# A change to a kernel

A Trainium2 kernel in raw Bass. Each change is traced through the code before it is run; then its result is given, and at the end why.

## The inputs

From the reference program:

~~~python
D_MODEL = 1024
BATCH = 1
SEQ = 1024
DEPTH = 1
DN_HEADS = 8
DN_HEAD_DIM = 128
DN_WIDTH = DN_HEADS * DN_HEAD_DIM
CONV_K = 4
CHUNK = 64
S5_WIDTH = D_MODEL // 2
S5_GROUP = 16
S5_GROUPS = S5_WIDTH // S5_GROUP
S5_STATE = 64
EPS = 1e-6
IN_COLS = 4 * DN_WIDTH + 2 * DN_HEADS + 2 * S5_WIDTH + 2 * D_MODEL
kernel_name = 'hybrid_deltanet_s5_adaln_block'
_drawn_inputs = setup_inputs
def setup_inputs(seed: int = 0) -> dict:
    key = jax.random.key(seed)
    ks = jax.random.split(key, 24)
    nrm = jax.random.normal
    L_, D_ = DEPTH, D_MODEL
    dt_dn = jnp.exp(jax.random.uniform(ks[4], (L_, DN_HEADS), minval=np.log(1e-3), maxval=np.log(1e-1)))
    lam_re = -0.5 + 0.01 * nrm(ks[8], (L_, S5_GROUPS, S5_STATE))
    lam_im = jnp.broadcast_to(np.pi * jnp.arange(S5_STATE, dtype=jnp.float32), (L_, S5_GROUPS, S5_STATE))
    return {
        'x': nrm(ks[0], (BATCH, SEQ, D_)),
        'c': nrm(ks[1], (BATCH, D_)),
        'w_ada': nrm(ks[2], (L_, D_, 3 * D_)) * (0.5 * D_ ** -0.5),
        'b_ada': 0.01 * nrm(ks[3], (L_, 3 * D_)),
        'w_in': nrm(ks[5], (L_, D_, IN_COLS)) * D_ ** -0.5,
        'dn_conv_w': nrm(ks[6], (L_, CONV_K, 3 * DN_WIDTH)) * CONV_K ** -0.5,
        'dn_a_log': jnp.log(jax.random.uniform(ks[7], (L_, DN_HEADS), minval=1.0, maxval=16.0)),
        'dn_dt_bias': dt_dn + jnp.log(-jnp.expm1(-dt_dn)),
        'dn_norm_w': 1.0 + 0.02 * nrm(ks[9], (L_, DN_HEAD_DIM)),
        'w_proj_a': nrm(ks[10], (L_, DN_WIDTH, D_)) * DN_WIDTH ** -0.5,
        's5_lambda_re': lam_re,
        's5_lambda_im': lam_im,
        's5_log_dt': jax.random.uniform(ks[11], (L_, S5_GROUPS), minval=np.log(1e-3), maxval=np.log(1e-1)),
        's5_b_re': nrm(ks[12], (L_, S5_GROUPS, S5_STATE, S5_GROUP)) * (2 * S5_GROUP) ** -0.5,
        's5_b_im': nrm(ks[13], (L_, S5_GROUPS, S5_STATE, S5_GROUP)) * (2 * S5_GROUP) ** -0.5,
        's5_c_re': nrm(ks[14], (L_, S5_GROUPS, S5_GROUP, S5_STATE)) * S5_STATE ** -0.5,
        's5_c_im': nrm(ks[15], (L_, S5_GROUPS, S5_GROUP, S5_STATE)) * S5_STATE ** -0.5,
        's5_d': nrm(ks[16], (L_, S5_WIDTH)),
        's5_glu_w': nrm(ks[17], (L_, S5_WIDTH, S5_WIDTH)) * S5_WIDTH ** -0.5,
        's5_glu_b': 0.01 * nrm(ks[18], (L_, S5_WIDTH)),
        'w_proj_b': nrm(ks[19], (L_, S5_WIDTH, D_)) * S5_WIDTH ** -0.5,
        'w_out': nrm(ks[20], (L_, D_, D_)) * D_ ** -0.5,
        'final_norm_w': 1.0 + 0.02 * nrm(ks[21], (D_,)),
    }
def setup_inputs(seed=0):
    import zlib
    import numpy as np
    out = dict(_drawn_inputs(seed))
    spreads = {}
    factors = {'b_ada': 8.0,
     'dn_norm_w': 22.071,
     's5_lambda_re': 64.0,
     's5_lambda_im': 43.816,
     's5_log_dt': 54.088,
     's5_b_re': 54.088,
     's5_b_im': 62.424,
     's5_c_re': 54.032,
     's5_c_im': 60.472,
     's5_glu_b': 64.0,
     'final_norm_w': 7.864,
     's5_glu_w': 3.725}
    for name, (base, spread) in spreads.items():
        noise = np.random.default_rng([zlib.crc32(name.encode()), seed]).standard_normal(out[name].shape)
        drawn = base * np.exp(spread * noise) if base else spread * noise
        out[name] = __import__('jax').numpy.asarray(drawn.astype(out[name].dtype))
    for name, factor in factors.items():
        out[name] = (out[name] * factor).astype(out[name].dtype)
    return out
~~~

## The kernel

This version passes the check below. Parts that the changes do not touch are left out, as marked.

~~~python
from contextlib import ExitStack
import concourse.bass as bass
from concourse import mybir
P = 128
D = 1024
T = 1024
HEADS, HD = 8, 128
KT = D // P
NT = T // P
HALF = T // 2
CONV_K = 4
S5W, GROUPS, GI, PS = 512, 32, 16, 64
CT = S5W // P
CG = P // GI
STEP = 8
NCH = T // STEP
EPS = 1e-6
NQ = 2
GT = NT // NQ
# ... lines 20 to 34 left out
def build_program(nc, a, out, oz_dram, yg_dram, mg_dram):
    ctx = ExitStack()
    with ctx:
        def sb_in(c):
            return lambda name, shape, dt=F32: c.enter_context(nc.sbuf_tensor(name, shape, dt))
        def sem(name):
            return ctx.enter_context(nc.semaphore(name))
# ... lines 42 to 47 left out
        pair = [ctx.enter_context(nc.psum_tensor(f"pair{n}", [P, 2, HALF], F32)) for n in range(2)]
        work = ctx.enter_context(nc.psum_tensor("work", [P, 4, 512], F32))
        ident = cst[:, IDENT, :]
# ... lines 51 to 53 left out
        w_used = sem("w_used")
        def load_w(sp, base, it=0, per=0, width=D, src=None):
# ... lines 56 to 61 left out
        def split_hi(act, base, it=0, per=0, width=D):
            act.wait_ge(w_landed[base % 2], it * (8 * per) + 16 * (base // 2 + 1))
            if base >= 2:
                act.wait_ge(w_used, it * per + (base - 1))
            act.activation(wH[:, base % 2, 0:width], raw[:, base % 2, 0:width], ACT.Copy).then_inc(w_hi, 1)
        def split_lo(pool, base, it=0, per=0, width=D):
            pool.wait_ge(w_hi, it * per + (base + 1))
            pool.tensor_tensor(wL[:, base % 2, 0:width], raw[:, base % 2, 0:width],
                               wH[:, base % 2, 0:width].bitcast(F32), ALU.subtract).then_inc(w_lo, 1)
# ... lines 71 to 78 left out
        with ExitStack() as c1:
# ... lines 80 to 95 left out
            with nc.Block() as block:
# ... lines 97 to 108 left out
                def _(act):
# ... lines 110 to 117 left out
                    for u in range(2 * KT):
                        k, n = u // 2, u % 2
                        act.wait_ge(hf_done, u + 1)
                        act.activation(hH[:, k, n * HALF:(n + 1) * HALF], hf[:, u % 4, :], ACT.Copy).then_inc(hH_done, 1)
# ... lines 122 to 154 left out
                def _(pe):
                    pe.wait_ge(c_in, 16)
                    for m in range(2):
# ... lines 158 to 163 left out
                        if m == 0:
                            pe.wait_ge(ada_done, 1)
                            pe.sem_inc(ada_used, 1)
                    pe.wait_ge(k_in, 16)
                    pe.wait_ge(xn_done, NT)
                    for u in range(2 * KT):
# ... lines 170 to 172 left out
                        for j in range(GT):
                            tr = pe.transpose(pair[u // 2 % 2][:, u % 2, j * P:(j + 1) * P],
                                              x[:, n * GT + j, k * P:(k + 1) * P], ident)
                        tr.then_inc(h_full, 1)
# ... lines 177 to 179 left out
        with ExitStack() as c2:
# ... lines 181 to 193 left out
            with nc.Block() as block:
# ... lines 195 to 206 left out
                def _(pe):
# ... lines 208 to 213 left out
                    mm.then_inc(w_used, 1)
                    pe.wait_ge(ba_copied, 1)
                    for n in range(NT):
                        tr = pe.transpose(work[:, 0, n * 16:(n + 1) * 16], baT[:, n * P:(n + 1) * P], cst[0:16, IDENT, 0:16])
                    tr.then_inc(ba_t, 1)
                    pe.wait_ge(col_dve, 3)
                    gg = g[:, :, :].rearrange("p h n -> p (h n)")
                    pe.matmul(work[:, 1, 0:64], cst[:, LE, :], gg, start=True, stop=True)
                    pe.matmul(work[:, 1, 64:128], cst[:, GT_, :], gg, start=True, stop=True)
                    pe.matmul(work[:, 1, 128:192], cst[:, ONES, :], gg, start=True, stop=True).then_inc(col_pe, 1)
                @block.scalar
                def _(act):
                    split_hi(act, 0)
                    split_hi(act, 1)
                    act.wait_ge(w_used, 1)
                    act.activation(baT[:, :], pair[0][0:16, :, :].rearrange("p a b -> p (a b)"), ACT.Copy).then_inc(ba_copied, 1)
                    split_hi(act, 2)
# ... lines 231 to 240 left out
                    act.activation(ex3[:, :, :].rearrange("p a b -> p (a b)"), work[:, 1, 0:192], ACT.Exp).then_inc(col_act, 1)
                @block.vector
                def _(dve):
                    dve.wait_ge(ba_t, 1)
                    dve.tensor_copy(ba[:, :, :].rearrange("p n c -> p (n c)"), work[:, 0, 0:16 * NT]).then_inc(ba_nat, 1)
# ... lines 246 to 270 left out
        gy = gsb("gy", [P, CT, T])
        with ExitStack() as c3:
            s3 = sb_in(c3)
            s5p = s3("s5p", [P, 3, GROUPS])
            s5b = s3("s5b", [P, 2, GROUPS, GI])
            s5c = s3("s5c", [P, 2, GROUPS, GI])
            s5d = s3("s5d", [P, CT])
            q = s3("q", [P, 14, GROUPS])
            are = s3("are", [P, STEP + 1, GROUPS])
            aim = s3("aim", [P, STEP + 1, GROUPS])
            pw = s3("pw", [P, 2, 4, GROUPS])
            ua = s3("ua", [P, STEP, GROUPS])
            va = s3("va", [P, STEP, GROUPS])
            ca = s3("ca", [P, STEP + 1, GROUPS])
            cb = s3("cb", [P, STEP + 1, GROUPS])
            bbst = s3("bbst", [P, GROUPS, GI])
            bbs = s3("bbs", [P, CG, GI])
            pt9 = s3("pt9", [P, CG, STEP + 1, GI])
            mg8 = s3("mg8", [P, CG])
            dsk = s3("dsk", [P, 1])
            rot = s3("rot", [P, 4, CG])
            uT = s3("uT", [P, T])
            un = s3("un", [P, CG, STEP, GI])
            ug = s3("ug", [P, CG, NCH])
            dg = s3("dg", [P, CG, P])
            w1 = s3("w1", [P, CG, P])
            w2 = s3("w2", [P, CG, P])
            p1 = s3("p1", [P, CG, STEP + 1, GI])
            p2 = s3("p2", [P, CG, STEP, GI])
            ctab = s3("ctab", [P, CG, NCH])
            stab = s3("stab", [P, CG, NCH])
            yin = s3("yin", [P, CG, NCH])
# ... lines 303 to 309 stand in the diff
            s5_in = sem("s5_in")
            par = sem("par")
            par_act = sem("par_act")
            bb_done = sem("bb_done")
            w_done, w_t, w12_done = sem("s5_w_done"), sem("s5_w_t"), sem("s5_w12_done")
            p_done, tab = sem("s5_p_done"), sem("s5_tab")
            uT_done, u_t, un_done, u_tt, ug_done = (sem(n) for n in ("uT_done", "u_t", "un_done", "u_tt", "ug_done"))
            s_full, state = sem("s_full"), sem("s5_state")
            z_act, z_dve = sem("z_act"), sem("z_dve")
# ... lines 319 to 325 stand in the diff
            with nc.Block() as block:
                @block.sync
                def _(sp):
                    for dst, n in ((s5p, "s5p"), (s5b, "s5b"), (s5c, "s5c"), (s5d, "s5d")):
                        ap = dst[tuple([slice(None)] * len(a[n].shape))]
                        sp.dma_start(ap, a[n]).then_inc(s5_in, 16)
                    sp.sem_inc(pz_stored, 16)
                    with sp.Fori(0, CT) as i:
# ... lines 334 to 340 stand in the diff
                        load_w(sp, 5, i, 2)
                        sp.wait_ge(pz_done, i + 1)
                        sp.dma_start(yg_dram[i], zs).then_inc(pz_stored, 16)
# ... lines 344 to 361 stand in the diff
                        tr.then_inc(u_t, 1)
                        pe.wait_ge(un_done, i * 2 + 2)
                        pe.wait_ge(w12_done, i * 6 + 6)
                        for gr in range(CG):
                            tr = pe.transpose(work[:, gr // 4, gr % 4 * P:(gr % 4 + 1) * P],
                                              un[:, gr, :, :].rearrange("p j i -> p (j i)"), ident)
                        tr.then_inc(u_tt, 1)
                        pe.wait_ge(p_done, i * 7 + 7)
                        for gr in range(CG):
                            mm = pe.matmul(work[0:GI, 2 + gr // 4, gr % 4 * P:(gr % 4 + 1) * P], bbs[:, gr, :],
# ... lines 372 to 377 stand in the diff
                        mm.then_inc(s_full, 1)
                        pe.wait_ge(w_lo, i * 2 + 3)
                        for n in range(2):
                            for k in range(KT):
                                mm = product3(pe, work[:, n, :], wH[:, 0, k * P:(k + 1) * P], wL[:, 0, k * P:(k + 1) * P],
                                              hH[:, k, n * HALF:(n + 1) * HALF], hL[:, k, n * HALF:(n + 1) * HALF], k == 0, k == KT - 1)
                        mm.then_inc(w_used, 1)
                        pe.wait_ge(dg_in, i * (16 * STEP) + 16 * STEP)
                        pe.wait_ge(state, i * 13 + 13)
                        for gr in range(CG):
                            dst = pair[0][:, gr // 4, gr % 4 * P:(gr % 4 + 1) * P]
                            pe.matmul(dst, ug[:, gr, :], dg[:, gr, :], start=True, stop=False)
# ... lines 390 to 401 stand in the diff
                    act.activation(Q(DTT), s5p[:, 2, :], ACT.Exp).then_inc(par_act, 1)
                    act.wait_ge(par, 11)
                    act.activation(Q(MAG), Q(LDT), ACT.Exp).then_inc(par_act, 1)
# ... lines 405 to 411 stand in the diff
                            act.activation(w1[:, 4 * n:4 * n + 4, :], src, ACT.Copy).then_inc(w12_done, 1)
                        for n in range(2):
# ... lines 414 to 423 stand in the diff
                        act.wait_ge(u_tt, i + 1)
                        for n in range(2):
                            act.activation(ug[:, 4 * n:4 * n + 4, :], work[:, n, :].rearrange("p (g c) -> p g c", g=4), ACT.Copy).then_inc(ug_done, 1)
                        act.wait_ge(k_full, i + 1)
# ... lines 428 to 443 stand in the diff
                    pool.wait_ge(par, 30)
                    pool.wait_ge(s5_in, 64)
                    br, bi = s5b[:, 0, :, :], s5b[:, 1, :, :]
                    fr = Q(T_A).unsqueeze(2).to_broadcast([P, GROUPS, GI])
                    fi = Q(T_B).unsqueeze(2).to_broadcast([P, GROUPS, GI])
                    pf = pt9[:, :, :, :].rearrange("p g k i -> p (g k i)")
                    r_, i_ = (pf[:, n * 512:(n + 1) * 512].rearrange("p (g i) -> p g i", i=GI) for n in range(2))
                    n = [0]
                    def link(ins):
                        n[0] += 1
                        ins.then_inc(bb_done, 1)
                        pool.wait_ge(bb_done, n[0])
                    link(pool.tensor_tensor(bbst[:, :, :], fi, bi, ALU.mult))
                    link(pool.tensor_tensor(r_, fr, br, ALU.mult))
                    link(pool.tensor_tensor(r_, r_, bbst[:, :, :], ALU.subtract))
                    link(pool.tensor_tensor(i_, fr, bi, ALU.mult))
                    link(pool.tensor_tensor(bbst[:, :, :], fi, br, ALU.mult))
                    link(pool.tensor_tensor(s5b[:, 1, :, :], i_, bbst[:, :, :], ALU.add))
                    link(pool.tensor_copy(s5b[:, 0, :, :], r_))
# ... lines 463 to 469 stand in the diff
                        A = lambda t, k0, k1: t[:, k0:k1, g8].rearrange("p k g -> p g k").unsqueeze(3).to_broadcast([P, CG, k1 - k0, GI])
                        C = lambda t, n: t.to_broadcast([P, CG, n, GI])
                        t9 = pt9[:, :, :, :]
                        t8 = pt9[:, :, 0:STEP, :]
                        m = [0]
                        def step(ins):
                            m[0] += 1
                            ins.then_inc(p_done, 1)
                            pool.wait_ge(p_done, i * 7 + m[0])
                        step(pool.tensor_tensor(p1[:, :, :, :], C(cre, STEP + 1), A(ca, 0, STEP + 1), ALU.mult))
                        step(pool.tensor_tensor(t9, C(cim, STEP + 1), A(cb, 0, STEP + 1), ALU.mult))
                        step(pool.tensor_tensor(p1[:, :, :, :], p1[:, :, :, :], t9, ALU.add))
                        step(pool.tensor_tensor(p2[:, :, :, :], C(cre, STEP), A(cb, 1, STEP + 1), ALU.mult))
# ... lines 483 to 494 stand in the diff
                    def link(ins):
                        n[0] += 1
                        ins.then_inc(par, 1)
                        dve.wait_ge(par, n[0])
                    tt = dve.tensor_tensor
# ... lines 500 to 513 left out
                    assert n[0] == 11
# ... lines 515 to 534 left out
                    assert n[0] == 30
# ... lines 536 to 549 left out
                        link(tt(x1, si, br, ALU.mult))
                        link(tt(aim[:, m + 1:2 * m + 1, :], x0, x1, ALU.add))
                    lo_, hi_ = slice(0, PS), slice(PS, P)
                    for dst, rows, src, sgn in ((ua, lo_, are, 1.0), (ua, hi_, aim, 1.0), (va, lo_, aim, -1.0), (va, hi_, are, 1.0),
                                                (ca, lo_, are, 1.0), (ca, hi_, aim, -1.0), (cb, lo_, aim, -1.0), (cb, hi_, are, -1.0)):
                        m = dst.shape[1]
                        link(dve.tensor_scalar(dst[rows, :, :], src[rows, 0:m, :], sgn, None, ALU.mult))
                    link(dve.memset(t1[:, :, 0:1], 0.0))
# ... lines 558 to 578 stand in the diff
                        step(dve.tensor_copy(rot[:, 1, :], q[:, SN, g8]))
                        step(dve.tensor_copy(ctab[:, :, 1:2], rot[:, 0, :].unsqueeze(2)))
                        step(dve.tensor_copy(stab[:, :, 1:2], rot[:, 1, :].unsqueeze(2)))
                        step(dve.tensor_copy(mg8[:, :], q[:, MG8, g8]))
                        step(dve.tensor_copy(dsk[:, :], s5d[:, bass.ds(i, 1)]))
                        k = 2
                        while k < NCH:
                            step(tt(rot[:, 2, :], rot[:, 0, :], rot[:, 0, :], ALU.mult))
                            step(tt(rot[:, 3, :], rot[:, 1, :], rot[:, 1, :], ALU.mult))
                            step(dve.scalar_tensor_tensor(rot[:, 1, :], rot[:, 0, :], 2.0, rot[:, 1, :], ALU.mult, ALU.mult))
                            step(tt(rot[:, 0, :], rot[:, 2, :], rot[:, 3, :], ALU.subtract))
                            cr = rot[:, 0, :].unsqueeze(2).to_broadcast([P, CG, k])
                            sr = rot[:, 1, :].unsqueeze(2).to_broadcast([P, CG, k])
                            x0, x1 = tmp[:, :, 0:k], yin[:, :, 0:k]
                            if k == 2:
                                dve.wait_ge(pz_stored, i * 16 + 16)
                            step(tt(x0, ctab[:, :, 0:k], cr, ALU.mult))
                            step(tt(x1, stab[:, :, 0:k], sr, ALU.mult))
                            step(tt(ctab[:, :, k:2 * k], x0, x1, ALU.subtract))
                            step(tt(x0, ctab[:, :, 0:k], sr, ALU.mult))
                            step(tt(x1, stab[:, :, 0:k], cr, ALU.mult))
                            step(tt(stab[:, :, k:2 * k], x0, x1, ALU.add))
                            k *= 2
                        assert m[0] == NTAB, m[0]
                        dve.wait_ge(w_t, i + 1)
                        dve.memset(dg[:, :, :], 0.0).then_inc(dg_zero, 1)
                        dve.wait_ge(s_full, i + 1)
                        m8 = lambda pp: pp[:, :, :].rearrange("p a (g c) -> p (a g) c", g=4)
                        tt(yin[:, :, :], m8(pair[1]), ctab[:, :, :], ALU.mult).then_inc(state, 1)
                        tt(tmp[:, :, :], m8(pair[0]), stab[:, :, :], ALU.mult).then_inc(state, 1)
                        dve.wait_ge(state, i * 13 + 2)
                        tt(yin[:, :, :], yin[:, :, :], tmp[:, :, :], ALU.add).then_inc(state, 1)
                        dve.wait_ge(state, i * 13 + 3)
                        for gr in range(CG):
                            dve.tensor_tensor_scan(tmp[:, gr, :], mg8[:, gr:gr + 1].to_broadcast([P, NCH]), yin[:, gr, :], 0.0,
                                                   ALU.mult, ALU.add).then_inc(state, 1)
                        dve.wait_ge(state, i * 13 + 11)
                        tt(t1[:, :, 1:NCH + 1], tmp[:, :, :], ctab[:, :, :], ALU.mult).then_inc(state, 1)
# ... lines 617 to 632 stand in the diff
            gH = s4("gH", [P, CT, T], F32R)
            gL = s4("gL", [P, CT, T], F32R)
            tg = s4("tg", [P, 2, T])
            glub = s4("glub", [P, CT])
            pz_in, gb_in, gH_done, gL_done, hb_done = sem("pz_in"), sem("gb_in"), sem("gH_done"), sem("gL_done"), sem("hb_done")
            glu_full, glu_act, yg_done, yg_stored = sem("glu_full"), sem("glu_act"), sem("yg_done"), sem("yg_stored")
            with nc.Block() as block:
                @block.sync
                def _(sp):
# ... lines 642 to 644 left out
                    for m in range(CT):
# ... lines 646 to 648 left out
                    sp.wait_ge(yg_stored, 16 * CT)
                @block.gpsimd
                def _(pool):
                    for m in range(CT):
                        pool.wait_ge(gH_done, m + 1)
                        pool.tensor_tensor(gL[:, m, :], gy[:, m, :], gH[:, m, :].bitcast(F32), ALU.subtract).then_inc(gL_done, 1)
                    split_lo(pool, 11)
                    split_lo(pool, 12)
                @block.tensor
                def _(pe):
                    pe.wait_ge(gL_done, CT)
                    for m in range(CT):
# ... lines 661 to 665 left out
                        for n in range(2):
                            for k in range(CT):
                                o = (m % 2) * HALF + k * P
                                mm = product3(pe, pair[m % 2][:, n, :], wH[:, sl, o:o + P], wL[:, sl, o:o + P],
                                              gH[:, k, n * HALF:(n + 1) * HALF], gL[:, k, n * HALF:(n + 1) * HALF], k == 0, k == CT - 1)
                        mm.then_inc(glu_full, 1)
                        if m % 2:
                            pe.wait_ge(glu_full, m + 1)
                            pe.sem_inc(w_used, 1)
                @block.scalar
                def _(act):
                    for m in range(CT):
                        act.activation(gH[:, m, :], gy[:, m, :], ACT.Copy).then_inc(gH_done, 1)
                    act.wait_ge(hb_done, 1)
                    for m in range(CT):
# ... lines 681 to 683 left out
                        act.activation(tg[:, m % 2, :], pair[m % 2][:, :, :].rearrange("p a b -> p (a b)"), ACT.Tanh,
                                       scale=0.25, bias=glub[:, m:m + 1]).then_inc(glu_act, 1)
                        if m % 2:
                            split_hi(act, 11 + m // 2)
                @block.vector
                def _(dve):
# ... lines 690 to 692 left out
                    for m in range(CT):
# ... lines 694 to 696 left out
        with ExitStack() as c5:
            s5 = sb_in(c5)
            qc, kc, vc = s5("qc", [P, T]), s5("kc", [P, T]), s5("vc", [P, T])
            zs = s5("zs5", [P, T])
            cin = s5("cin", [P, CONV_K - 1 + T])
            acc = s5("acc", [P, T])
            th = s5("th5", [P, T])
# ... lines 704 to 711 left out
            st = s5("state", [P, P])
# ... lines 713 to 765 left out
            def proj_units(pe, base, it, u0, u1):
                for u in range(u0, u1):
# ... lines 768 to 777 left out
                    if u % 16 == 15:
                        mm.then_inc(w_used, 1)
            def act_copy(act, base, it, s):
                act.wait_ge(w_used, it * 4 + (base + s + 1))
                act.wait_ge(conv_step, it * 12 + (4 * s + 13))
                act.activation(cin[:, CONV_K - 1:], pair[s % 2][:, :, :].rearrange("p a b -> p (a b)"), ACT.Copy).then_inc(cin_ready, 1)
            def act_tanh(act, it, s):
# ... lines 785 to 789 left out
                act.activation(th[:, :], acc[:, :], ACT.Tanh, scale=0.5).then_inc(th_ready, 1)
            def dve_conv(dve, it, s, tap):
                if tap == 0:
                    dve.wait_ge(cin_ready, it * 3 + (s + 4))
                    dve.wait_ge(conv_ready, it * 3 + (3 + s))
                    dve.tensor_scalar(acc[:, :], cin[:, 0:T], cw[:, CONV_K * s:CONV_K * s + 1], None, ALU.mult).then_inc(conv_step, 1)
# ... lines 796 to 799 left out
            def dve_silu(dve, it, s):
                dve.wait_ge(th_ready, it * 4 + (s + 5))
                dve.scalar_tensor_tensor((qc, kc, vc)[s][:, :], th[:, :], 1.0, acc[:, :], ALU.add, ALU.mult).then_inc(conv_ready, 1)
            def act_z(act, base, it):
                act.wait_ge(w_used, it * 4 + (base + 4))
                act.wait_ge(conv_ready, it * 3 + 6)
                act.activation(th[:, :], pair[1][:, :, :].rearrange("p a b -> p (a b)"), ACT.Tanh, scale=0.5).then_inc(th_ready, 1)
# ... lines 807 to 812 left out
            def pe_turn(pe, i, proj):
# ... lines 814 to 818 left out
                def trans(name, src, g):
                    bank = t.fill(name)
                    for n in range(GT):
                        tr = pe.transpose(bank[:, n * P:(n + 1) * P], src(GT * g + n), ident)
                    tr.then_inc(full_of(name), 1)
# ... lines 824 to 907 left out
            def act_turn(act, i, proj):
                t = Turn(act, i)
                base = TILE_HEAD + 4
                def copy(name, dst, g, scale=1.0):
                    act.activation(flat(dst, g), t.filled(name), ACT.Copy, scale=scale).then_inc(evicted_of(name), 1)
# ... lines 913 to 937 left out
                for n in range(NT):
                    act.activation(vnew[:, :], t.filled(f"vn{n}")[:, 0:P], ACT.Copy).then_inc(evicted_of(f"vn{n}"), 1)
# ... lines 940 to 949 left out
            def dve_turn(dve, i, proj):
# ... lines 951 to 1020 left out
                for g in range(NQ):
                    dve.wait_ge(zs_ready, i + 1)
                    bank = t.filled(f"on{g}")
                    dve.scalar_tensor_tensor(flat("oz", g), bank, nw[:, 0:1], zs[:, g * HALF:(g + 1) * HALF], ALU.mult, ALU.mult).then_inc(R_["oz"], 1)
                    dve.wait_ge(R_["oz"], i * NQ + (g + 1))
                    dve.sem_inc(evicted_of(f"on{g}"), 1)
# ... lines 1027 to 1096 left out
            with nc.Block() as block:
                @block.sync
                def _(sp):
                    sp.dma_start(cw_all[:, :, :], a["conv"]).then_inc(conv_in, 16)
                    sp.dma_start(nw[:, :], a["normw"]).then_inc(conv_in, 16)
                    sp.sem_inc(oz_stored, 16)
# ... lines 1103 to 1110 left out
                def _(pe):
                    for u in range(64):
# ... lines 1113 to 1120 left out
                        if u % 16 == 15:
                            mm.then_inc(w_used, 1)
                    for b in range(4):
                        pe.sem_inc(evicted[b], 1)
# ... lines 1125 to 1128 left out
                def _(act):
                    for s in range(4):
                        if s < 3:
                            act.wait_ge(w_used, TILE_HEAD + s + 1)
                            act.wait_ge(conv_step, 4 * s + 1)
                            act.activation(cin[:, CONV_K - 1:], pair[s % 2][:, :, :].rearrange("p a b -> p (a b)"), ACT.Copy).then_inc(cin_ready, 1)
# ... lines 1135 to 1138 left out
                            act.activation(th[:, :], acc[:, :], ACT.Tanh, scale=0.5).then_inc(th_ready, 1)
                        else:
                            act.wait_ge(w_used, TILE_HEAD + 4)
                            split_hi(act, TILE_HEAD + 5)
                            act.wait_ge(conv_ready, 3)
                            act.activation(th[:, :], pair[1][:, :, :].rearrange("p a b -> p (a b)"), ACT.Tanh, scale=0.5).then_inc(th_ready, 1)
# ... lines 1145 to 1157 left out
                def _(dve):
                    dve.memset(cin[:, 0:CONV_K - 1], 0.0).then_inc(const_ready, 1)
                    dve.sem_inc(conv_step, 1)
# ... lines 1161 to 1165 left out
                    for s in range(3):
# ... lines 1167 to 1169 left out
                        dve.tensor_scalar(acc[:, :], cin[:, 0:T], cw[:, CONV_K * s:CONV_K * s + 1], None, ALU.mult).then_inc(conv_step, 1)
# ... lines 1171 to 1175 left out
                        dve.scalar_tensor_tensor((qc, kc, vc)[s][:, :], th[:, :], 1.0, acc[:, :], ALU.add, ALU.mult).then_inc(conv_ready, 1)
# ... lines 1177 to 1183 left out
        with ExitStack() as c6:
# ... lines 1185 to 1200 left out
            def merge_pe(pe, i):
                for s, (dst, xh, xl, kt) in enumerate(((pair[0], hH, hL, KT), (pair[1], hH, hL, KT),
# ... lines 1203 to 1216 left out
                    mm.then_inc(w_used, 1)
            def merge_act(act, i, last):
                for s in range(4):
                    act.wait_ge(w_used, i * 4 + (TILE_MERGE + s + 1))
# ... lines 1221 to 1226 left out
            def merge_dve_turn(dve, i):
                dve.wait_ge(gate_act, i * 2 + 4)
                dve.wait_ge(w_used, i * 4 + (TILE_MERGE + 3))
# ... lines 1230 to 1233 left out
                dve.wait_ge(w_used, i * 4 + (TILE_MERGE + 4))
                dve.wait_ge(merge_dve, i * 4 + 6)
                dve.wait_ge(mg_stored, i * 16 + 16)
                dve.tensor_tensor(stg[:, MG, :], stg[:, TB, :], work[:, 2:4, :].rearrange("p a b -> p (a b)"), ALU.mult).then_inc(merge_dve, 1)
# ... lines 1238 to 1244 left out
            with nc.Block() as block:
                @block.sync
                def _(sp):
# ... lines 1248 to 1251 left out
                    sp.sem_inc(mg_stored, 16)
# ... lines 1253 to 1261 left out
                def _(act):
                    act.sem_inc(gate_act, 2)
                    for j in range(NB):
                        act.wait_ge(b_landed[j % 4], 16 * (j // 4 + 1))
                        act.activation(hi_of(j), stg[:, j % 4, :], ACT.Copy).then_inc(bH_done, 1)
# ... lines 1267 to 1281 left out
                def _(dve):
# ... lines 1283 to 1285 left out
                    dve.sem_inc(merge_dve, 4)
# ... lines 1287 to 1289 left out
        with ExitStack() as c7:
# ... lines 1291 to 1311 left out
            with nc.Block() as block:
                @block.sync
                def _(sp):
# ... lines 1315 to 1320 left out
                    for s in range(2):
                        sp.sem_inc(out_stored[s], 16)
# ... lines 1323 to 1334 left out
                def _(pe):
# ... lines 1336 to 1343 left out
                    with pe.Fori(0, NT // 2) as i:
                        for s in range(2):
# ... lines 1346 to 1352 left out
                            mm.then_inc(w_used, 1)
                @block.scalar
                def _(act):
# ... lines 1356 to 1359 left out
                    for k in range(KT):
                        act.wait_ge(wo_in[k], 16)
                        act.activation(woH[:, k, :], wo[:, k, :], ACT.Copy).then_inc(woH_done, 1)
                    act.wait_ge(gate_full, 1)
                    act.dma_start(wg[:, :, :], a["wada"][2][:, :, HALF:D]).then_inc(wg_in, 16)
                    act.sem_inc(sq7_done, 1)
# ... lines 1366 to 1386 left out
                def _(dve):
# ... lines 1388 to 1395 left out
                    dve.tensor_tensor(gate[:, :], gate[:, :], work[:, 0:2, :].rearrange("p a b -> p (a b)"), ALU.add).then_inc(gate_done, 1)
# ... lines 1397 to 1400 left out
                    dve.sem_inc(out_dve, 8)
                    with dve.Fori(0, NT // 2) as i:
                        for s in range(2):
                            dve.wait_ge(w_used, i * 2 + (TILE_OUT + s + 1))
                            dve.wait_ge(out_stored[s], i * 16 + 16)
                            dve.tensor_tensor(y[:, s, :], pair[s][:, :, :].rearrange("p a b -> p (a b)"), gate[:, :], ALU.mult).then_inc(out_dve, 1)
# ... lines 1407 to 1484 left out
~~~

## The check

Each version is built for the chip and then run in the instruction-level simulator with its race detector on. The run must end, and the outputs must be finite and agree with the reference within bounds. A version can fail by a data race, a semaphore race, a deadlock, NaN or inf, wrong values, a read of memory that it has not written, or a refusal by the build. The simulator fills memory that was never written with NaN and refuses most reads of bytes that still belong to an earlier tile.

## Change 1, to the kernel above

~~~diff
--- before.py
+++ after.py
@@ -303,7 +303,8 @@
             tmp = s3("tmp", [P, CG, NCH])
             t1 = s3("t1", [P, CG, NCH + 1])
             t2 = s3("t2", [P, CG, NCH + 1])
-            yT, th, zs = tmp[:, :, :].rearrange("p a b -> p (a b)"), w2[:, :, :].rearrange("p a b -> p (a b)"), yin[:, :, :].rearrange("p a b -> p (a b)")
+            yT, th = s3("yT", [P, T])[:, :], s3("th3", [P, T])[:, :]
+            zs = yin[:, :, :].rearrange("p a b -> p (a b)")
             ksb = w1[0:GI, :, :]
             LR, LI, DTT, TH, LDT, NN, SN, SH, CC, MAG, MG8, T_A, T_B, DEN = range(14)
             Q = lambda n: q[:, n, :]
@@ -319,7 +320,7 @@
             k_full, k_done, dg_zero = sem("k_full"), sem("k_done"), sem("dg_zero")
             dg_in = sem("dg_in")
             y_full, yn_done, y_t = sem("y_full"), sem("yn_done"), sem("y_t")
-            tail_dve, tail_act, tail_pool = sem("tail_dve"), sem("tail_act"), sem("tail_pool")
+            tail_dve, tail_act = sem("tail_dve"), sem("tail_act")
             turn_end = sem("turn_end")
             pz_done, pz_stored = sem("pz_done"), sem("pz_stored")
             NTAB = 8 + 10 * 6
@@ -334,7 +335,7 @@
                         for jr in range(STEP):
                             if jr == 0:
                                 sp.wait_ge(dg_zero, i + 1)
-                                sp.wait_ge(k_done, i * 2 + 2)
+                                sp.wait_ge(k_done, i * 2 + 4)
                             sp.dma_start(dg[jr * GI:(jr + 1) * GI, :, (STEP - 1 - jr) * GI:P],
                                          ksb[:, :, 0:(jr + 1) * GI]).then_inc(dg_in, 16)
                         load_w(sp, 4, i, 2)
@@ -344,18 +345,22 @@
                     sp.wait_ge(pz_stored, 16 * CT + 16)
                 @block.tensor
                 def _(pe):
+                    pe.sem_inc(y_full, 1)
                     with pe.Fori(0, CT) as i:
-                        pe.wait_ge(w_done, i * 3 + 3)
-                        for gr in range(CG):
-                            tr = pe.transpose(work[:, gr // 4, gr % 4 * P:(gr % 4 + 1) * P], dg[:, gr, :], ident)
-                        tr.then_inc(w_t, 1)
                         pe.wait_ge(w_lo, i * 2 + 2)
+                        pe.wait_ge(yn_done, i * 2 + 2)
                         for n in range(2):
                             for k in range(KT):
                                 mm = product3(pe, pair[0][:, n, :], wH[:, 1, k * P:(k + 1) * P], wL[:, 1, k * P:(k + 1) * P],
                                               hH[:, k, n * HALF:(n + 1) * HALF], hL[:, k, n * HALF:(n + 1) * HALF], k == 0, k == KT - 1)
                         mm.then_inc(w_used, 1)
+                        pe.wait_ge(w_done, i * 3 + 3)
+                        pe.wait_ge(z_dve, i + 1)
+                        for gr in range(CG):
+                            tr = pe.transpose(work[:, gr // 4, gr % 4 * P:(gr % 4 + 1) * P], dg[:, gr, :], ident)
+                        tr.then_inc(w_t, 1)
                         pe.wait_ge(uT_done, i + 1)
+                        pe.wait_ge(k_done, i * 2 + 2)
                         for jr in range(STEP):
                             tr = pe.transpose(work[:, 2 + jr // 4, jr % 4 * P:(jr % 4 + 1) * P],
                                               uT[:, STEP - 1 - jr::STEP], ident)
@@ -372,6 +377,7 @@
                                            p1[:, gr, 0:STEP, :].rearrange("p k i -> p (k i)"), start=True, stop=True)
                         mm.then_inc(k_full, 1)
                         pe.wait_ge(ug_done, i * 2 + 2)
+                        pe.wait_ge(tail_dve, i * 4 + 2)
                         for gr in range(CG):
                             pe.matmul(pair[1][:, gr // 4, gr % 4 * P:(gr % 4 + 1) * P], w1[:, gr, :], ug[:, gr, :], start=True, stop=True)
                             mm = pe.matmul(pair[0][:, gr // 4, gr % 4 * P:(gr % 4 + 1) * P], w2[:, gr, :], ug[:, gr, :], start=True, stop=True)
@@ -390,12 +396,11 @@
                             pe.matmul(dst, t1[:, gr, 0:NCH], p1[:, gr, 1:STEP + 1, :].rearrange("p k i -> p (k i)"), start=False, stop=False)
                             mm = pe.matmul(dst, t2[:, gr, 0:NCH], p2[:, gr, :, :].rearrange("p k i -> p (k i)"), start=False, stop=True)
                         mm.then_inc(y_full, 1)
-                        pe.wait_ge(yn_done, i * 2 + 2)
+                        pe.wait_ge(yn_done, i * 2 + 4)
                         yn = un[:, :, :, :].rearrange("p g j i -> p (g j i)").rearrange("p (j c) -> p j c", j=STEP)
                         for j in range(STEP):
                             tr = pe.transpose(pair[1][:, j // 4, j % 4 * P:(j % 4 + 1) * P], yn[:, j, :], ident)
                         tr.then_inc(y_t, 1)
-                        pe.wait_ge(turn_end, i + 1)
                 @block.scalar
                 def _(act):
                     act.wait_ge(s5_in, 64)
@@ -405,7 +410,12 @@
                     act.activation(Q(MG8), Q(LDT), ACT.Exp, scale=float(STEP)).then_inc(par_act, 1)
                     act.activation(Q(SN), Q(TH), ACT.Sin).then_inc(par_act, 1)
                     act.activation(Q(SH), Q(TH), ACT.Sin, scale=0.5).then_inc(par_act, 1)
+                    act.sem_inc(yn_done, 2)
+                    act.sem_inc(k_done, 2)
                     with act.Fori(0, CT) as i:
+                        act.wait_ge(w_used, i * 2 + 2)
+                        act.wait_ge(tail_dve, i * 4 + 2)
+                        act.activation(uT[:, :], pair[0][:, :, :].rearrange("p a b -> p (a b)"), ACT.Copy).then_inc(uT_done, 1)
                         act.wait_ge(w_t, i + 1)
                         for n in range(2):
                             src = work[:, n, :].rearrange("p (g s) -> p g s", g=4)
@@ -414,10 +424,8 @@
                             src = work[:, n, :].rearrange("p (g s) -> p g s", g=4)
                             act.activation(w2[:, 4 * n:4 * n + 4, 0:PS], src[:, :, PS:P], ACT.Copy).then_inc(w12_done, 1)
                             act.activation(w2[:, 4 * n:4 * n + 4, PS:P], src[:, :, 0:PS], ACT.Copy, scale=-1.0).then_inc(w12_done, 1)
-                        act.wait_ge(w_used, i * 2 + 2)
-                        act.activation(uT[:, :], pair[0][:, :, :].rearrange("p a b -> p (a b)"), ACT.Copy).then_inc(uT_done, 1)
-                        split_hi(act, 3, i, 2)
                         act.wait_ge(u_t, i + 1)
+                        act.wait_ge(y_t, i + 1)
                         for n in range(2):
                             act.activation(un[:, :, 4 * n:4 * n + 4, :], work[:, 2 + n, :].rearrange("p (j g i) -> p g j i", j=4, g=CG),
                                            ACT.Copy).then_inc(un_done, 1)
@@ -428,16 +436,17 @@
                         act.wait_ge(s_full, i + 1)
                         for n in range(2):
                             act.activation(ksb[:, 4 * n:4 * n + 4, :], work[0:GI, 2 + n, :].rearrange("p (g c) -> p g c", g=4), ACT.Copy).then_inc(k_done, 1)
+                        split_hi(act, 3, i, 2)
                         act.wait_ge(w_used, i * 2 + 3)
                         split_hi(act, 4, i, 2)
                         act.activation(th, work[:, 0:2, :].rearrange("p a b -> p (a b)"), ACT.Tanh, scale=0.5).then_inc(z_act, 1)
-                        act.wait_ge(y_full, i + 1)
+                        act.wait_ge(y_full, i + 2)
                         for n in range(2):
                             act.activation(un[:, :, :, :].rearrange("p g j i -> p (g j i)").rearrange("p (j g i) -> p g j i", j=STEP, g=CG)[:, 4 * n:4 * n + 4, :, :],
                                            pair[0][:, n, :].rearrange("p (g j i) -> p g j i", g=4, j=STEP), ACT.Copy).then_inc(yn_done, 1)
-                        act.wait_ge(tail_dve, i * 3 + 2)
+                        act.wait_ge(tail_dve, i * 4 + 4)
                         act.activation(th, yT, ACT.Square).then_inc(tail_act, 1)
-                        act.wait_ge(tail_dve, i * 3 + 3)
+                        act.wait_ge(tail_dve, i * 4 + 6)
                         act.activation(th, th, ACT.Tanh, scale=0.7978845608028654).then_inc(tail_act, 1)
                 @block.gpsimd
                 def _(pool):
@@ -463,7 +472,7 @@
                     link(pool.tensor_copy(bbst[0:PS, :, :], s5b[0:PS, 0, :, :]))
                     link(pool.tensor_copy(bbst[PS:P, :, :], s5b[PS:P, 1, :, :]))
                     with pool.Fori(0, CT) as i:
-                        split_lo(pool, 3, i, 2)
+                        pool.wait_ge(y_full, i + 1)
                         g8 = bass.ds(i * CG, CG)
                         cre = s5c[:, 0, g8, :].unsqueeze(2)
                         cim = s5c[:, 1, g8, :].unsqueeze(2)
@@ -483,12 +492,8 @@
                         step(pool.tensor_tensor(t8, C(cim, STEP), A(ca, 1, STEP + 1), ALU.mult))
                         step(pool.tensor_tensor(p2[:, :, :, :], p2[:, :, :, :], t8, ALU.subtract))
                         step(pool.tensor_copy(bbs[:, :, :], bbst[:, g8, :]))
+                        split_lo(pool, 3, i, 2)
                         split_lo(pool, 4, i, 2)
-                        pool.wait_ge(tail_act, i * 2 + 1)
-                        pool.tensor_tensor(th, th, yT, ALU.mult).then_inc(tail_pool, 1)
-                        pool.wait_ge(turn_end, i + 1)
-                        pool.wait_ge(z_dve, i + 1)
-                        pool.tensor_tensor(zs, zs, gy[:, i, :], ALU.mult).then_inc(pz_done, 1)
                 @block.vector
                 def _(dve):
                     n = [0]
@@ -558,21 +563,23 @@
                     link(dve.memset(t2[:, :, 0:1], 0.0))
                     par_done = n[0]
                     dve.wait_ge(bb_done, 9)
-                    with dve.Fori(0, CT) as i:
-                        g8 = bass.ds(i * CG, CG)
+                    v4 = lambda t: t[:, :, :].rearrange("p g (k i) -> p g k i", i=GI)
+                    def powers(i, j):
+                        g8 = bass.ds(j * CG, CG)
                         B = lambda c: s5b[:, c, g8, :].unsqueeze(2).to_broadcast([P, CG, STEP, GI])
                         A = lambda t: t[:, :, g8].rearrange("p k g -> p g k").unsqueeze(3).to_broadcast([P, CG, STEP, GI])
-                        v4 = lambda t: t[:, :, :].rearrange("p g (k i) -> p g k i", i=GI)
                         tt(v4(dg), B(0), A(ua), ALU.mult).then_inc(w_done, 1)
                         tt(v4(tmp), B(1), A(va), ALU.mult).then_inc(w_done, 1)
                         dve.wait_ge(w_done, i * 3 + 2)
                         tt(v4(dg), v4(dg), v4(tmp), ALU.add).then_inc(w_done, 1)
+                        dve.wait_ge(w_done, i * 3 + 3)
+                    def turn(i, last):
+                        g8 = bass.ds(i * CG, CG)
                         m = [0]
-                        def step(ins, wait=True):
+                        def step(ins):
                             m[0] += 1
                             ins.then_inc(tab, 1)
-                            if wait:
-                                dve.wait_ge(tab, i * NTAB + m[0])
+                            dve.wait_ge(tab, i * NTAB + m[0])
                         step(dve.memset(ctab[:, :, 0:1], 1.0))
                         step(dve.memset(stab[:, :, 0:1], 0.0))
                         step(dve.tensor_copy(rot[:, 0, :], q[:, CC, g8]))
@@ -617,16 +624,30 @@
                         tt(t2[:, :, 1:NCH + 1], tmp[:, :, :], stab[:, :, :], ALU.mult).then_inc(state, 1)
                         dve.wait_ge(z_act, i + 1)
                         dve.scalar_tensor_tensor(zs, th, 1.0, work[:, 0:2, :].rearrange("p a b -> p (a b)"), ALU.add, ALU.mult).then_inc(z_dve, 1)
-                        dve.wait_ge(y_t, i + 1)
+                        if not last:
+                            dve.wait_ge(y_full, i + 2)
+                            dve.wait_ge(state, i * 13 + 13)
+                            powers(i + 1, i + 1)
+                        dve.wait_ge(y_t, i + 2)
                         jc = lambda t, b: t.rearrange("p (c j) -> p j c", j=STEP)[:, 4 * b:4 * b + 4, :]
                         for b in range(2):
                             dve.scalar_tensor_tensor(jc(yT, b), jc(uT[:, :], b), dsk[:, 0:1],
                                                      pair[1][:, b, :].rearrange("p (j c) -> p j c", j=4), ALU.mult, ALU.add).then_inc(tail_dve, 1)
-                        dve.wait_ge(tail_pool, i + 1)
+                        dve.wait_ge(tail_act, i * 2 + 1)
+                        tt(th, th, yT, ALU.mult).then_inc(tail_dve, 1)
+                        dve.wait_ge(tail_dve, i * 4 + 5)
                         dve.scalar_tensor_tensor(th, th, 0.044715, yT, ALU.mult, ALU.add).then_inc(tail_dve, 1)
                         dve.wait_ge(tail_act, i * 2 + 2)
                         dve.scalar_tensor_tensor(gy[:, i, :], th, 1.0, yT, ALU.add, ALU.mult).then_inc(turn_end, 1)
                         dve.wait_ge(turn_end, i + 1)
+                        tt(zs, zs, gy[:, i, :], ALU.mult).then_inc(pz_done, 1)
+                    powers(0, 0)
+                    dve.sem_inc(tail_dve, 2)
+                    dve.sem_inc(z_dve, 1)
+                    dve.sem_inc(y_t, 1)
+                    with dve.Fori(0, CT - 1) as i:
+                        turn(i, False)
+                    turn(CT - 1, True)
         with ExitStack() as c4:
             s4 = sb_in(c4)
             pz = s4("pz", [P, CT, T])
~~~

### Trace

1. Hunks in order.
 - Allocation: `yT` and `th` get their own [P, T] tensors. `tmp` and `w2` lose those aliases; `zs` stays on `yin`.
 - Semaphores: `tail_pool` goes.
 - sync: the `ksb` DMA waits `k_done` at `i * 2 + 4`.
 - tensor: `y_full` is seeded with 1. The projection into `pair[0]` moves before the `dg` transposes. New waits on `yn_done`, `z_dve`, `k_done` and `tail_dve`; the `turn_end` wait is gone.
 - scalar: `yn_done` and `k_done` are seeded with 2. The `uT` copy moves to the front, `split_hi(act, 3, i, 2)` moves after the `ksb` copies, and there is a new `y_t` wait.
 - gpsimd: `split_lo(pool, 3, i, 2)` moves from the loop head to after the p steps. The loop head becomes `pool.wait_ge(y_full, i + 1)`. The `th` and `zs` products leave.
 - vector: `powers` is split out and run one turn ahead (`dg`, `tmp`). `tail_dve` and `z_dve`, and also `y_t`, are seeded. The two products arrive, and the last turn is peeled.

2. Space: the growth is 2 x 4096 = 8192 bytes per partition. The resident allocations are partly left out, so no total can be formed. Both names are written before use: `th` by the Tanh of `work`, `yT` by the vector engine before Square.

3. Seeded counts, trips 0, 1 and 3.
 - `tail_dve` starts at 2 and gains 4 per turn: 2 halves of `yT`, the `th` product, the 0.044715 step. Turn 0 gives 4, 5, 6; the waits are 4, 5, 6. Turn 1 starts at 6 = `i * 4 + 2`. Turn 3 starts at 14 and ends at 18.
 - `yn_done` starts at 2: turn 0 opens at 2 and PE later wants 4; turn 3 opens at 8 and wants 10.
 - `k_done` is the same.
 - `y_full` starts at 1: act and dve want `i + 2`, which turn i's last matmul reaches.
 - `z_dve` starts at 1, so turn i's `i + 1` means the previous turn's read of `work[:, 0:2]` is done.
 - `y_t` is raised by both vector and PE. Can PE's first increment stand in for the seed? PE's first `y_t` follows `yn_done`, which follows act's own `y_t` wait for 1, so only the seed can meet that wait. No semaphore race there.

4. PSUM, turn i to i+1.
 - `pair[0]` is overwritten after `yn_done` 2i+4, when act has read the y result.
 - `pair[1]` is overwritten after `tail_dve` 4(i+1)+2, so both reads into `yT` are over.
 - `work[:, 0:2]` is covered by `z_dve`, and `work[:, 2:4]` by `k_done`.
 Each bank has a wait for its last reader.

5. SBUF, `dg` and `tmp`: `powers(i + 1, i + 1)` runs after `dve.wait_ge(y_full, i + 2)` and `dve.wait_ge(state, i * 13 + 13)`. PE has therefore passed `dg_in` and read `dg`, and the two products from `tmp` are done. `ksb` aliases `w1`: act rewrites `w1` after `w_t` i+2, which follows that `powers`, which follows the DMAs. `un` is rewritten after `y_t` i+2, so PE's transposes of `yn` are finished. These hold.

6. `tt(zs, zs, gy[:, i, :], ALU.mult)` reads `zs`, written earlier on the vector engine with no `z_dve` wait in between. The Trainium skill's VectorE page warns that a same-engine read after write is unsafe with nothing between, and says that one intervening op removes it. Several ops stand between, and `dve.wait_ge(turn_end, i + 1)` waits on a later one. `gy` itself is covered by that wait. The next turn's `yin` write sits behind `pz_stored`, and the store waits `pz_done` at i + 1.

7. gpsimd loop, first trip. Its first instruction is now `pool.wait_ge(y_full, i + 1)`, that is 1. PE's seed `pe.sem_inc(y_full, 1)` is the first line of PE's block and waits for nothing. So at i = 0 this wait says nothing about the vector engine.
 The next instructions are `step(pool.tensor_tensor(p1[...], C(cre, STEP + 1), A(ca, 0, STEP + 1), ALU.mult))` and the one that reads `cb`. What orders the writes of `ca` and `cb` before them?

8. The writes are on the vector engine: `link(dve.tensor_scalar(dst[rows, :, :], src[rows, 0:m, :], sgn, None, ALU.mult))`, with `ca` and `cb` among the destinations. They come after `assert n[0] == 30` and after the links that build `are` and `aim`, so each raises `par` above 30. The pool's only wait on `par` is `pool.wait_ge(par, 30)`, which ends before any of them. Its later waits are `s5_in` 64, its own `bb_done` and its own `p_done`. None is raised by the vector engine after `par` 30.

9. Could `bb_done` order it the other way? `dve.wait_ge(bb_done, 9)` makes the vector engine wait for the pool, after its `ca`/`cb` writes. It does not hold the pool back. `s5c`, the other operand, is loaded under `s5_in`, so that one is fine.

10. How did the old head order it? `split_lo(pool, 3, i, 2)` waits `w_hi` at `it * per + (base + 1)` = 4. That increment was act's `split_hi(act, 3, 0, 2)`, placed after `act.wait_ge(w_t, i + 1)`. `w_t` came from PE after `w_done` 3, and `w_done` from the vector engine after every `par` link. That chain is what covered `ca` and `cb`. In the new order `split_lo` comes after all seven steps, so the chain starts too late. The `pool` loop head is shown whole in the hunk, with no other wait.

11. Later trips: at i = 1 the wait is `y_full` 2, reached by PE after `state` 13, so the tables are long complete. Only trip 0 is open.

12. Which shape does trip 0 take? From `par` = 30 the pool runs nine links, seven over 512 elements a partition, while the vector engine runs small links over 32 to 288 elements. The vector engine may well finish first, leaving right values. Even so, nothing orders the accesses, and that does not depend on the timing. If the pool were ahead, it would read unwritten `ca`.

13. Remaining: a cycle? In turn 0, PE needs `yn_done` from act's seed after its parameter activations, and `z_dve` after `powers(0, 0)`. `split_hi(act, 3, ...)` needs `w_used` 2, already met, and `split_lo` 3 then serves PE's turn 1. No cycle shows.

14. Weighing: the counts, banks and reused buffers hold. The unordered read of `ca` and `cb` by gpsimd in the first trip against the vector writes is present on every schedule, and the race detector should report it. A read of unwritten bytes is the less likely form, needing the pool to win. The forecast is a data race.

Verdict before the run: it fails with a data race (chance of passing: 4 in 100).

### Result

The version failed with a data race.

~~~text
RaceCondition: Single-core race (core 0)
READ(ca) without proper synchronization with prior op WRITE(ca) which is DVE instruction #104, but this READ is only synchronized with DVE instructions through #69.
Prior Instruction I-1194 : DVE TensorScalarPtr wait:S[par]>=64 out=[dt.float32@ca_set:[[288, 64], [1, 288]]] in=[dt.float32@are_set:[[288, 64], [1, 288]], 1] op0=AluOpType.mult reverse0=False op1=AluOpType.bypass reverse1=False apply_transpose=False is_tensor_scalar_addr=False is_scalar_tensor_tensor=False is_tensor_tensor_scan=False negate_second_output=False  update:S[par]++1
Current Instruction I-989 :  PL TensorTensor out=[dt.float32@p1_set:[[1152, 128], [1, 1152]]] in=[dt.float32@s5c_set:R[Pool_tmp_996][[1024, 128], [16, 8], [0, 9], [1, 16]], dt.float32@ca_set:R[Pool_tmp_1000][[288, 128], [1, 8], [32, 9], [0, 16]]] op=AluOpType.mult  update:S[s5_p_done]++1
~~~

## Trying a fix

Steps 7 to 10 found this fault. The message's WRITE(ca) is DVE instruction #104, a link past `par` 30; the pool's first p1 step is synchronized with DVE only through #69. The pool needs one vector completion after the ca and cb writes.

~~~diff
--- before.py
+++ after.py
@@ -472,4 +472,5 @@
                     link(pool.tensor_copy(bbst[0:PS, :, :], s5b[0:PS, 0, :, :]))
                     link(pool.tensor_copy(bbst[PS:P, :, :], s5b[PS:P, 1, :, :]))
+                    pool.wait_ge(w_done, 3)
                     with pool.Fori(0, CT) as i:
                         pool.wait_ge(y_full, i + 1)
~~~

`w_done` reaches 3 at the end of `powers(0, 0)`, after every `par` link, so both ca and cb are covered. `powers(0, 0)` needs `bb_done` 9, which the pool has raised before the new wait, so no cycle forms. Later `w_done` increments follow the three counted. Reuse of `th` across turns holds through `pz_done`, the base 4 load and `split_hi`. The left-out allocations and a race hidden by the first report remain the risk. Chance of passing: 86 in 100.

The patched version passed the check.

The pass confirms that the wait on `w_done` 3 orders the first reads of `ca` and `cb`; the patched version was not run on a chip. The wait cures the fault, but it also holds the pool's first steps behind the products of `powers(0, 0)`. A wait on `par` at 68, the last `cb` link, would also cover both tables without ordering the pool after those products; it was not run. The forecast's `th` chain partly guesses at the left-out body of `load_w`.

## Why change 1 failed

The rule comes from the Trainium skill's architecture page: engines run in parallel, and only a semaphore orders them. A seeded count that no vector work precedes supplies no such order. Before the change, the first trip was protected by `split_lo(pool, 3, i, 2)` at the loop head, through act and PE. A chip has the same hazard; whether values go wrong there depends on timing, and it was not run on one.

The trace in hindsight. The forecast was right. Steps 7, 8 and 10 decided it, and step 9 rightly ruled out `bb_done`.

Step 12 miscounts: "nine links, seven over 512 elements a partition". All nine cover 512 elements a partition (`GROUPS` x `GI` = 32 x 16); the last two merely use 64 partitions each. Its range of 32 to 288 elements also leaves out the two memset links after the `cb` writes, over 8 elements a partition each. Its guess that the vector engine may finish first rests partly on left-out lines; the message does name the write of `ca` as the prior operation, which fits that guess for this run.

The recounts in step 3 hold. The patched version keeps the seeds and the new `dg`, `tmp`, `zs` and PSUM orders of steps 3 to 6, and its run ended without a deadlock, as step 13 expected, so the checker found nothing there. The trace named no second fault, and the run showed none.

To carry over. When a wait is moved later in an engine's loop, list every earlier producer it ordered by way of other engines, and check the first trip separately when the replacement wait is met by a seeded increment.
